# A change to a kernel

A Trainium2 kernel in Tile. Each change is traced through the code before it is run; then its result is given, and at the end why.

## The inputs

From the reference program:

~~~python
D_MODEL = 1024
BATCH = 1
SEQ = 256
DEPTH = 1
HEAD_DIM = 64
MOBA_HEADS = 8
MOBA_BLOCK = 256
MOBA_TOPK = 3
MOBA_Q_CHUNK = 8
DSA_HEADS = 8
DSA_TOPK = 256
DSA_Q_CHUNK = 16
IDX_HEADS = 8
IDX_DIM = 64
MEM_LEN = 256
X_HEADS = 4
X_HEAD_DIM = 128
ROPE_THETA = 10000.0
RMS_EPS = 1e-6
N_BRANCH = 3
MOBA_W = MOBA_HEADS * HEAD_DIM
DSA_W = DSA_HEADS * HEAD_DIM
X_W = X_HEADS * X_HEAD_DIM
IN_SIZES = (MOBA_W, MOBA_W, MOBA_W, MOBA_W, DSA_W, DSA_W, DSA_W, DSA_W,
            IDX_HEADS * IDX_DIM, IDX_DIM, IDX_HEADS, X_W, X_W, N_BRANCH * D_MODEL)
IN_WIDTH = 4 * MOBA_W + 4 * DSA_W + IDX_HEADS * IDX_DIM + IDX_DIM + IDX_HEADS + 2 * X_W + N_BRANCH * D_MODEL
kernel_name = 'hybrid_moba_dsa_xattn_gated_block'
NEG_INF = -jnp.inf
_drawn_inputs = setup_inputs
def setup_inputs(seed: int = 0) -> dict:
    key = jax.random.key(seed)
    ks = jax.random.split(key, 12)
    f32 = jnp.float32
    nrm = lambda k, shape, s: jax.random.normal(k, shape, f32) * s
    return {
        'x': nrm(ks[0], (BATCH, SEQ, D_MODEL), 1.0),
        'mem': nrm(ks[1], (BATCH, MEM_LEN, D_MODEL), 1.0),
        'g_in': 1.0 + nrm(ks[2], (DEPTH, D_MODEL), 0.02),
        'w_in': nrm(ks[3], (DEPTH, D_MODEL, IN_WIDTH), D_MODEL ** -0.5),
        'b_merge': nrm(ks[4], (DEPTH, N_BRANCH * D_MODEL), 0.1),
        'g_mem': 1.0 + nrm(ks[5], (DEPTH, D_MODEL), 0.02),
        'w_mem_kv': nrm(ks[6], (DEPTH, D_MODEL, 2 * X_W), D_MODEL ** -0.5),
        'w_up_moba': nrm(ks[7], (DEPTH, MOBA_W, D_MODEL), MOBA_W ** -0.5),
        'w_up_dsa': nrm(ks[8], (DEPTH, DSA_W, D_MODEL), DSA_W ** -0.5),
        'w_up_cross': nrm(ks[9], (DEPTH, X_W, D_MODEL), X_W ** -0.5),
        'w_out': nrm(ks[10], (DEPTH, D_MODEL, D_MODEL), D_MODEL ** -0.5),
        'g_final': 1.0 + nrm(ks[11], (D_MODEL,), 0.02),
    }
def setup_inputs(seed=0):
    import zlib
    import numpy as np
    out = dict(_drawn_inputs(seed))
    spreads = {}
    factors = {'g_in': 5.924, 'b_merge': 8.0, 'g_mem': 8.0, 'g_final': 2.828}
    for name, (base, spread) in spreads.items():
        noise = np.random.default_rng([zlib.crc32(name.encode()), seed]).standard_normal(out[name].shape)
        drawn = base * np.exp(spread * noise) if base else spread * noise
        out[name] = __import__('jax').numpy.asarray(drawn.astype(out[name].dtype))
    for name, factor in factors.items():
        out[name] = (out[name] * factor).astype(out[name].dtype)
    return out
~~~

## The kernel

This version passes the check below. Parts that the changes do not touch are left out, as marked.

~~~python
from collections import defaultdict
from contextlib import ExitStack, nullcontext
import concourse.bass as bass
import concourse.tile as tile
from concourse import mybir
from concourse._compat import with_exitstack
F32 = mybir.dt.float32
F32R = mybir.dt.float32r
AF = mybir.ActivationFunctionType
OP = mybir.AluOpType
AX = mybir.AxisListType
P = 128
S = 256
D = 1024
NK = D // P
NH = 8
HD = 64
XH = 4
TOPK = 64
EPS = 1e-6
NEG = -1e30
TAKEN = -3e38
IN_BLOCKS = [
# ... lines 24 to 43 left out
IN_BLOCKS = [
    (name + suffix, part)
    for name, parts in IN_BLOCKS
    for suffix, part in (
        (("", [(parts[0][0], P)]), ("+", [(parts[0][0] + P, P)]))
        if sum(c for _, c in parts) == 2 * P else (("", parts),)
    )
]
SPLIT_AHEAD = 3
LOAD_AHEAD = 6
WRAW = 4
WARM = 9
HALVED = 2
ORDER = (
    "mk0", "mk1", "i0", "dq0", "xq0", "i1", "dq1", "dk0", "dk1", "xk0", "xq1", "dv", "xk1",
    "xv", "mg0", "mg1", "dg0", "dg1", "xg0", "xg1", "l10", "l01", "l00", "u00", "l02", "u10",
    "l20", "l03", "u01", "u02", "l21", "u03", "u20", "l11", "u11", "l22", "l23", "u21", "l12",
    "l13", "u12", "u13", "u23", "u22",
)
LOAD_ROWS = -2
X_STATS = 6
IDX = (27, 29, 33.5)
TURNS = (('mq', 8.5, 15.5), ('mk', 13.5, 20.5), ('dq', 27, 30), ('dk', 34, 37.5))
M_PAIRS = ((23, 25.5), (24, 27.5), (26.5, 29.5), (29.5, 31.5))
D_PAIRS = ((43.5, 47.5), (47.5, 49), (52, 53.5), (54.5, 55.5))
X_HEADS = ((41.5, 44), (44.5, 46.5), (49, 51), (50.5, 52.5))
GATES = 59.5
LO_BEHIND = {29: "mpl0"}
MEM = (2, 7, 11, 15, 21.5)
def block_places(blocks, nk):
    places, at = {}, 0
    for name, parts in blocks:
        n = sum(c for _, c in parts)
        places[name] = (at, n)
        at += P * nk * n
    return places
class Steps:
    def __init__(self):
        self.steps = []
        self.side = defaultdict(list)
        self.first = {}
        self.end = {}
    def add(self, load, mm):
        self.steps.append((load, mm))
    def at(self, step, fn, *args):
        self.side[step].append((fn, args))
@with_exitstack
def hybrid_layer_kernel(
# ... lines 92 to 104 left out
):
    nc = tc.nc
    const = ctx.enter_context(tc.tile_pool(name="const", bufs=1))
    raws = ctx.enter_context(tc.tile_pool(name="raws", bufs=4))
    ws = ctx.enter_context(tc.tile_pool(name="ws", bufs=SPLIT_AHEAD + 2))
    work = ctx.enter_context(tc.tile_pool(name="work", bufs=2))
    keep = ctx.enter_context(tc.tile_pool(name="keep", bufs=1))
    psum = ctx.enter_context(tc.tile_pool(name="psum", bufs=1, space=bass.MemoryType.PSUM))
# ... lines 113 to 115 left out
    at = plan.at
    def k4(nm, dt=F32):
        return keep.tile([P, 4, S], dt, name=nm, tag="t4", bufs=6)
    cst = const.tile([P, 512], F32, name="cst")
    x_first = const.tile([P, S + 2 * NK + 24], F32, name="x_first")
    ones = const.tile([P, P], F32, name="ones")
    eps_t = const.tile([P, 1], F32, name="eps_t")
    tab = const.tile([P, 2, P], F32, name="tab")
    tabT = const.tile([P, 2, S], F32, name="tabT")
    bias_c = const.tile([P, 3 * P], F32, name="bias_c")
    iw = const.tile([P, 2, NH], F32, name="iw")
    rB = const.tile([P, S], F32, name="rB")
    mB = const.tile([P, S], F32, name="mB")
    xs_rstd = const.tile([P, 2], F32, name="xs_rstd")
    ident_r = const.tile([P, P], F32R, name="ident_r")
    x_rstd = const.tile([P, 2], F32, name="x_rstd")
    m_rstd = const.tile([P, 2], F32, name="m_rstd")
# ... lines 133 to 136 left out
    def load_act(src_t, gcol, nm, pair, queue=nc.sync):
        if pair == 0:
            acts[nm, "raw"] = raws.tile([P, NK, S], F32, name=f"{nm}T", tag="xr", bufs=1)
            acts[nm] = [
                keep.tile([P, NK, S], F32R, name=f"{nm}{p}", tag=f"{nm}{p}") for p in ("hi", "lo")
# ... lines 142 to 152 left out
    def split_act(raw, hi, lo, gcol, pair, nm):
        for j in range(2):
            k = 2 * pair + j
            g = x_first[:, S + gcol + k : S + gcol + k + 1]
            src = x_first[:, 0:S] if nm == "x" and k == 0 else raw[:, j, :]
            nc.scalar.activation(hi[:, k, :], src, AF.Copy, scale=g)
            nc.vector.scalar_tensor_tensor(
                lo[:, k, :], src, g, hi[:, k, :].bitcast(F32),
                op0=OP.mult, op1=OP.subtract,
            )
        if nm == "e":
            square_sum(raw, nm, pair)
    def square_sum(raw, nm, pair):
        sq = work.tile([P, 2, S], F32, name=f"{nm}sq{pair}", tag=("nat" if pair == 0 else "gate"),
                       bufs=3)
        nc.scalar.activation(sq, raw, AF.Square)
        if pair == 0:
            acts[nm, "sq"] = sq
        else:
            nc.vector.tensor_tensor(acts[nm, "sq"], acts[nm, "sq"], sq, op=OP.add)
    def row_sums(nm):
        ps = psum.tile([P, 512], F32, name=f"{nm}ss", tag="tp", bufs=1)
        for t in range(2):
            for j in range(2):
                nc.tensor.matmul(
                    ps[:, t : t + 1], acts[nm, "sq"][:, j, t * P : (t + 1) * P], ones[:, 0:1],
                    start=j == 0, stop=j == 1,
                )
        return ps[:, 0:2]
    def rsqrt(r, ss, nm):
        v, sd, e = (work.tile([P, 2], F32, name=f"{nm}n{i}", tag=f"n{i}") for i in range(3))
        nc.vector.tensor_scalar(v, ss, 1.0 / D, EPS, op0=OP.mult, op1=OP.add)
        nc.scalar.activation(sd, v, AF.Sqrt)
        nc.vector.reciprocal(r, sd)
        nc.vector.tensor_tensor(e, r, r, op=OP.mult)
        nc.vector.tensor_tensor(e, e, v, op=OP.mult)
        nc.vector.tensor_scalar(e, e, -0.5, 1.5, op0=OP.mult, op1=OP.add)
        nc.vector.tensor_tensor(r, r, e, op=OP.mult)
    loaded, halves = {}, {}
    last_hi = [None]
    def load_weights(s, j=None, queue=nc.sync):
        src, off, nk_all, n, k0, nk = plan.steps[s][0]
        if not j:
            loaded[s] = raws.tile([P, nk, n], F32, name=f"w{s}r", tag="wraw", bufs=WRAW)
        a, b = (0, nk) if j is None else (j, j + 1)
        v = bass.AP(
            tensor=src.tensor, offset=src.offset + off + (k0 + a) * n,
            ap=[[nk_all * n, P], [1, (b - a) * n]],
        )
        queue.dma_start(loaded[s][:, a:b, :].rearrange("p k n -> p (k n)"), v)
    marks = {}
    def split_weights(s):
        raw = loaded.pop(s)
        shape = list(raw.shape)
        hi = ws.tile(shape, F32R, name=f"w{s}h", tag="whi")
        lo = ws.tile(shape, F32R, name=f"w{s}l", tag="wlo")
        part = 1 if s < HALVED + 2 else shape[1]
        for j in range(0, shape[1], part):
            ks = slice(j, j + part)
            last_hi[0] = nc.scalar.copy(hi[:, ks, :], raw[:, ks, :]).ins
            with tc.issue_after(marks[LO_BEHIND[s]]) if s in LO_BEHIND else nullcontext():
                nc.vector.tensor_sub(lo[:, ks, :], raw[:, ks, :], hi[:, ks, :].bitcast(F32))
        halves[s] = (hi, lo)
    def product(ps, a, b, first, last):
        (ah, al), (bh, bl) = a, b
        nc.tensor.matmul(ps, ah, bh, start=first, stop=False)
        nc.tensor.matmul(ps, ah, bl, start=False, stop=False)
        nc.tensor.matmul(ps, al, bh, start=False, stop=last)
    accs = {}
    def acc_bank(nm):
        tag, bufs = {"mq1": ("sc", 2), "mk0": ("y", 1)}.get(nm[0:3], ("mm", 4))
        return psum.tile([P, 512], F32, name=f"{nm}ps", tag=tag, bufs=bufs)
    def acc_tiles(nm):
        accs[nm] = [acc_bank(f"{nm}_{t}") for t in range(2)]
    def gemm(nm, act, src, place, nk=NK):
        off, n = place
        plan.first[nm] = len(plan.steps)
        for k0 in range(0, nk, 2):
            def mm(w, half, k0=k0):
                if k0 + half == 0:
                    acc_tiles(nm)
                a = act()
                k = k0 + half
                for i, (p, q) in enumerate(((0, 0), (0, 1), (1, 0))):
                    for t in range(2):
                        nc.tensor.matmul(
                            accs[nm][t][:, :n], a[p](k, slice(t * P, (t + 1) * P)),
                            w[q][:, half, :], start=k + i == 0, stop=k + i == nk + 1,
                        )
            plan.add((src, off, nk, n, k0, 2), mm)
        plan.end[nm] = len(plan.steps)
    def products_t(ps, w, act, ks, nk, cols):
        a = act()
        for kk, k in enumerate(ks):
            product(
                ps, (w[0][:, kk, cols], w[1][:, kk, cols]),
                (a[0](k, slice(0, S)), a[1](k, slice(0, S))), k == 0, k == nk - 1,
            )
    def gemm_t(nm, act, src, off):
        plan.first[nm] = len(plan.steps)
        for f in range(2):
            def mm(w, half, f=f):
                if f + half == 0:
                    accs[nm] = acc_bank(nm).rearrange("p (f s) -> p f s", f=2)
                products_t(
                    accs[nm][:, f, :], [p[:, 4 * half : 4 * half + 4, :] for p in w],
                    act, range(4 * half, 4 * half + 4), NK, slice(0, P),
                )
            plan.add((src, off + f * P * NK * P, NK, P, 0, NK), mm)
        plan.end[nm] = len(plan.steps)
    def gemm_u(nm, act, src, off):
        plan.first[nm] = len(plan.steps)
        def mm(w, half):
            if half == 0:
                accs[nm] = acc_bank(nm).rearrange("p (f s) -> p f s", f=2)
            products_t(accs[nm][:, half, :], w, act, range(4), 4, slice(half * P, half * P + P))
        plan.add((src, off, 4, 2 * P, 0, 4), mm)
        plan.end[nm] = len(plan.steps)
    def gemm_kv(nm, off):
        for k0 in range(0, NK, 4):
            def mm(w, half, k0=k0):
                if k0 + half == 0:
                    accs[nm] = [acc_bank(f"{nm}_{f}")[:, 0:S] for f in range(2)]
                for f in range(2):
                    products_t(
                        accs[nm][f], [p[:, 2 * half : 2 * half + 2, :] for p in w], act_m,
                        range(k0 + 2 * half, k0 + 2 * half + 2), NK, slice(f * P, f * P + P),
                    )
            plan.add((w_kv, off, NK, 2 * P, k0, 4), mm)
        plan.end[nm] = len(plan.steps)
    def gemm_k(nm, act, src, place):
        off, n = place
        for k0 in range(0, NK, 2):
            def mm(w, half, k0=k0):
                if k0 + half == 0:
                    for hf in range(2):
                        accs[f"{nm}{hf}"] = [acc_bank(f"{nm}{hf}_{f}")[:, 0:S] for f in range(2)]
                for f in range(4):
                    products_t(
                        accs[f"{nm}{f // 2}"][f % 2], [p[:, half : half + 1, :] for p in w],
                        act, (k0 + half,), NK, slice(f * P, f * P + P),
                    )
            plan.add((src, off, NK, n, k0, 2), mm)
    def blocks_of(pair):
        return [lambda k, c, p=p: p[:, k, c] for p in pair]
    def act_x():
        return blocks_of(acts["x"])
    def act_m():
        return blocks_of(acts["e"])
    gated_y, u_split = {}, {}
    gemm("mv", act_x, w_in, in_places["mv"])
    gemm_k("mq", act_x, w_in, in_places["mq"])
    plan.steps = [plan.steps[4 * b + r] for r in range(4) for b in range(2)]
    plan.end.update({"mv": 7, "mq": 8, "mq0": 8, "mq1": 8})
    for nm in ORDER:
        if nm in ("i0", "i1", "dv"):
            gemm(nm, act_x, w_in, in_places[nm])
        elif nm == "xv":
            gemm(nm, act_m, w_kv, (P * NK * 512, 512))
        elif nm[0:2] == "xk":
            gemm_kv(nm, P * NK * 256 * int(nm[2]))
        elif nm[0] == "u":
            b, c = int(nm[1]), int(nm[2])
# ... lines 316 to 319 left out
    def rope(z, nh, t, r, nm):
        w = nh * HD
        t1 = work.tile([P, 512], F32, name=f"{nm}t1", tag="t1")
        t2 = work.tile([P, 512], F32, name=f"{nm}t2", tag="t2")
# ... lines 324 to 336 left out
    def nat_tile(nm):
        return work.tile([P, 512], F32, name=nm, tag="nat", bufs=3)
    idx = {}
    def idx_evac0():
        for t in range(2):
            idx["nat", t] = nat_tile(f"iq{t}")
            z = accs["i0"][t]
            rope(z[:, 0:256], 4, t, idx["nat", t][:, 0:256], f"i0{t}")
            nc.vector.tensor_scalar(
                iw[:, t, :], z[:, 256:264], x_rstd[:, t : t + 1], float(NH**-0.5),
                op0=OP.mult, op1=OP.mult,
            )
    def idx_evac1():
        for t in range(2):
            z = accs["i1"][t]
            rope(z[:, 0:256], 4, t, idx["nat", t][:, 256:512], f"i1{t}")
            ik = work.tile([P, HD], F32, name=f"ik{t}", tag="ik")
            rope(z[:, 256:320], 1, t, ik, f"ik{t}")
            qs = idx["qs", t] = k4(f"iqs{t}", F32R).rearrange("p a b -> p (a b)").rearrange(
                "p (h d) -> p h d", h=NH
            )
            ks = work.tile([P, 2, P], F32R, name=f"iks{t}", tag="iks")
            q3 = idx["nat", t].rearrange("p (h d) -> p h d", h=NH)
            nc.scalar.copy(qs[:, :, 0:HD], q3)
            nc.vector.tensor_sub(qs[:, :, HD:P], q3, qs[:, :, 0:HD].bitcast(F32))
            nc.scalar.copy(ks[:, 0, 0:HD], ik)
            nc.vector.tensor_sub(ks[:, 0, HD:P], ik, ks[:, 0, 0:HD].bitcast(F32))
            nc.gpsimd.tensor_copy(ks[:, 1, 0:HD], ks[:, 0, HD:P])
            nc.gpsimd.tensor_copy(ks[:, 1, HD:P], ks[:, 0, 0:HD])
            idx["ks", t] = ks
    def idx_transpose(t):
        if t == 0:
            idx["q"] = [k4(f"iqT{j}", F32R) for j in range(2)]
            idx["k"] = keep.tile([P, 2, S], F32R, name="ikT", tag="ikT")
            for nm in ("sel", "acc", "wk"):
                idx[nm] = keep.tile([P, 3 * P], F32, name=nm, tag=nm)
        tok = slice(t * P, (t + 1) * P)
        for j in range(2):
            tp = psum.tile([P, 4, P], F32R, name=f"iqt{t}{j}", tag="sc", bufs=2)
            for g in range(4):
                nc.tensor.transpose(tp[:, g, :], idx["qs", t][:, 4 * j + g, :], ident_r)
            nc.scalar.copy(idx["q"][j][:, :, tok], tp)
        tp = psum.tile([P, 2, S], F32R, name=f"ikt{t}", tag="tp", bufs=1)
        for j in range(2):
            nc.tensor.transpose(tp[:, j, 0:P], idx["ks", t][:, j, :], ident_r)
        nc.vector.tensor_copy(idx["k"][:, :, tok], tp[:, :, 0:P])
    PARTS = ((0, slice(0, P)), (1, slice(P, 3 * P)))
    def scores(tiles, nm, b):
        q, k = ([big[nm + x, p] for p in range(2)] for x in "qk")
        for q0, c, n in ((0, 0, P), (P, P, S)):
            for i, (qp, kp) in enumerate(((0, 0), (0, 1), (1, 0))):
                for e in range(2):
                    own = slice(HD * e, HD * e + HD)
                    nc.tensor.matmul(
                        tiles[e][:, c : c + n], q[qp][own, b, q0 : q0 + P], k[kp][own, b, 0:n],
                        start=i == 0, stop=i == 2,
                    )
    def idx_head(g):
        lg = psum.tile([P, 512], F32, name=f"lg{g}", tag="sc", bufs=2)
        q = idx["q"][g // 4][:, g % 4, :]
        for q0, q1, c, n in ((0, P, 0, P), (P, S, P, S)):
            for j in range(2):
                nc.tensor.matmul(
                    lg[:, c : c + n], q[:, q0:q1], idx["k"][:, j, 0:n], start=j == 0, stop=j == 1
                )
        rl = work.tile([P, 3 * P], F32, name=f"rl{g}", tag="ms")
        nc.scalar.activation(rl, lg[:, : 3 * P], AF.Relu, scale=HD**-0.5)
        acc = idx["acc"]
        for t, c in PARTS:
            nc.vector.scalar_tensor_tensor(
                acc[:, c], rl[:, c], iw[:, t, g : g + 1], (bias_c if g == 0 else acc)[:, c],
                op0=OP.mult, op1=OP.add,
            )
    def idx_round(r):
        src, wk = idx["acc" if r == 0 else "wk"], idx["wk"]
        m8 = [work.tile([P, 8], F32, name=f"m8_{r}{t}", tag="m8", bufs=4) for t in range(2)]
        for t, c in PARTS:
            nc.vector.max(m8[t], src[:, c])
        for t, c in PARTS:
            nc.vector.match_replace(
                out=wk[:, c], in_to_replace=m8[t], in_values=src[:, c], imm_value=TAKEN
            )
    def idx_select():
        sel = idx["sel"]
        nc.vector.tensor_scalar(sel, idx["wk"], TAKEN / 2, NEG, op0=OP.is_gt, op1=OP.mult)
        nc.vector.tensor_add(sel, sel, bias_c)
    big = {}
    def qk_evac(nm, hf):
        if hf == 0:
            big[nm] = k4(f"{nm}T")
        dst, z = big[nm][:, 2 * hf : 2 * hf + 2, :], accs[f"{nm}{hf}"]
        if nm == "mq":
            for f in range(2):
                nc.scalar.copy(dst[:, f, :], z[f])
        else:
            nc.scalar.copy(dst, z)
    def qk_swap(nm):
        sw = work.tile([P, 4, S], F32, name=f"{nm}sw", tag="sw", bufs=1)
        for p in range(0, P, 32):
            nc.sync.dma_start(sw[p : p + 32], big[nm][p ^ 32 : (p ^ 32) + 32])
        big[nm, "sw"] = sw
    def qk_rope(nm):
        q, sw = big[nm], big.pop((nm, "sw"))
        cos, sin = (tabT[:, j, :].unsqueeze(1).to_broadcast([P, 4, S]) for j in range(2))
        nc.vector.tensor_tensor(q, q, cos, op=OP.mult)
        nc.vector.tensor_tensor(sw, sw, sin, op=OP.mult)
        nc.vector.tensor_tensor(q, q, sw, op=OP.add)
    def qk_halves(nm):
        hi, lo = (
            keep.tile([P, 4, S], F32R, name=f"{nm}{p}", tag=f"{nm[1]}{p}") for p in ("hi", "lo")
        )
        nc.scalar.copy(hi, big[nm])
        nc.vector.tensor_sub(lo, big[nm], hi.bitcast(F32))
        big[nm, 0], big[nm, 1] = hi, lo
    def pair_rows(r):
        return r.unsqueeze(1).to_broadcast([P, 2, S])
    def xk_evac(hf):
        if hf == 0:
            big["xk"] = (k4("xkh", F32R), k4("xkl", F32R))
        kh, kl = (p[:, 2 * hf : 2 * hf + 2, :] for p in big["xk"])
        sk = work.tile([P, 2, S], F32, name=f"xk{hf}", tag="nat", bufs=3)
        for f in range(2):
            nc.vector.tensor_tensor(sk[:, f, :], accs[f"xk{hf}"][f], mB, op=OP.mult)
        nc.scalar.copy(kh, sk)
        nc.vector.tensor_sub(kl, sk, kh.bitcast(F32))
    def xq_evac(hf):
        if hf == 0:
            big["xq"] = raws.tile([P, 2, 4, S], F32R, name="xqT", tag="xr", bufs=1)
        z = accs[f"xq{hf}"]
        qh, ql = (big["xq"][:, p, 2 * hf : 2 * hf + 2, :] for p in range(2))
        nc.scalar.copy(qh, z)
        nc.vector.tensor_sub(ql, z, qh.bitcast(F32))
    def xv_evac():
        big["xv"] = [
            k4(nm, F32R).rearrange("p a b -> p (a b)").rearrange("p (t d) -> p t d", t=2)
            for nm in ("xvh", "xvl")
        ]
        for t in range(2):
            z, r = accs["xv"][t], m_rstd[:, t : t + 1]
            vh, vl = (p[:, t, :] for p in big["xv"])
            nc.scalar.activation(vh, z, AF.Copy, scale=r)
            nc.vector.scalar_tensor_tensor(
                vl, z, r, vh.bitcast(F32), op0=OP.mult, op1=OP.subtract
            )
    def v_evac(nm):
        big[nm] = keep.tile([P, 2, NH, 2, HD], F32R, name=nm, tag="vv")
        for t in range(2):
            z, r = accs[nm][t], x_rstd[:, t : t + 1]
            z = z.rearrange("p (h d) -> p h d", h=NH)
            vh, vl = (big[nm][:, t, :, p, :] for p in range(2))
            nc.scalar.activation(vh, z, AF.Copy, scale=r)
            nc.vector.scalar_tensor_tensor(
                vl, z, r, vh.bitcast(F32), op0=OP.mult, op1=OP.subtract
            )
    prs = {}
    def self_scores(nm, b, bias):
        tiles = [
            psum.tile([P, 512], F32, name=f"{nm}sc{2 * b + e}", tag="sc", bufs=2) for e in range(2)
        ]
        scores(tiles, nm, b)
        for hd, sc in zip((2 * b, 2 * b + 1), tiles):
            ms = work.tile([P, 3 * P], F32, name=f"{nm}ms{hd}", tag="ms")
            st = work.tile([P, 6], F32, name=f"{nm}st{hd}", tag="st", bufs=4)
            pr = work.tile([P, 4 * P], F32, name=f"{nm}pr{hd}", tag="pr", bufs=4)
            for t, c in PARTS:
                nc.vector.tensor_tensor_reduce(
                    out=ms[:, c], in0=sc[:, c], in1=bias()[:, c], op0=OP.add, op1=OP.min,
                    scale=-(HD**-0.5), scalar=3e38, accum_out=st[:, t : t + 1],
                )
                big["last_exp"] = nc.scalar.activation(
                    pr[:, c], ms[:, c], AF.Exp, bias=st[:, t : t + 1], scale=-1.0,
                    accum_out=st[:, 2 + t : 3 + t],
                )
            prs[nm, hd] = (pr, st)
    def self_scale(nm, hd):
        pr, st = prs[nm, hd]
        nc.vector.reciprocal(st[:, 4:6], st[:, 2:4])
        for t, c in PARTS:
            nc.gpsimd.tensor_scalar(
                pr[:, c], pr[:, c], st[:, 4 + t : 5 + t], 1.0, op0=OP.mult, op1=OP.mult
            )
    def self_transpose(nm, hd):
        pr, _ = prs.pop((nm, hd))
        ph, pl = prs[nm, "t", hd] = [
            work.tile([P, 3 * P], F32R, name=f"{nm}p{p}{hd}", tag=f"pt{p}") for p in "hl"
        ]
        tp = psum.tile([P, 512], F32, name=f"{nm}tp{hd}", tag="tp", bufs=1)
        for q in range(3):
            nc.tensor.transpose(tp[:, q * P : (q + 1) * P], pr[:, q * P : (q + 1) * P], ident)
        nc.scalar.copy(ph, tp[:, 0 : 3 * P])
        marks[f"{nm}pl{hd}"] = nc.vector.tensor_sub(pl, tp[:, 0 : 3 * P], ph.bitcast(F32)).ins
    def self_values(nm, hd):
        pt, v = prs.pop((nm, "t", hd)), big[nm + "v"]
# ... lines 530 to 532 left out
        if e == 0:
            big[nm + "ya"] = psum.tile([P, 2, S], F32, name=f"{nm}ya{b}", tag="y", bufs=1)
        ya = big[nm + "ya"][:, e, :]
        for k, o, c in ((0, slice(0, S), slice(0, S)), (1, slice(P, S), slice(S, 3 * P))):
            for i, p in enumerate(pt):
                nc.tensor.matmul(
                    ya[:, o], v[:, k, hd, :, :], p[:, c], start=k + i == 0, stop=k + i == 2
                )
        own, other = (slice(HD * i, HD * i + HD) for i in (e, 1 - e))
        y = big[nm + "y"][own, b, :]
        nc.scalar.copy(y, ya[other, :])
        nc.vector.tensor_tensor(y, y, ya[own, :], op=OP.add)
    def cross_scores(hd):
        sc = psum.tile([P, 2, S], F32, name=f"xsc{hd}", tag="sc", bufs=2)
        kT = [p[:, hd, :] for p in big["xk"]]
        for t in range(2):
            tok = slice(t * P, (t + 1) * P)
            product(sc[:, t, :], [big["xq"][:, p, hd, tok] for p in range(2)], kT, True, True)
        st = work.tile([P, 6], F32, name=f"xst{hd}", tag="st", bufs=4)
        nc.vector.tensor_reduce(st[:, 0:2], sc, axis=AX.X, op=OP.max, negate=True)
        nc.vector.tensor_tensor(st[:, 0:2], st[:, 0:2], xs_rstd, op=OP.mult)
        pr = work.tile([P, 4 * P], F32, name=f"xpr{hd}", tag="pr", bufs=4)
        pr3 = pr.rearrange("p (t c) -> p t c", t=2)
        for t in range(2):
            big["last_exp"] = nc.scalar.activation(
                pr3[:, t, :], sc[:, t, :], AF.Exp, bias=st[:, t : t + 1],
                scale=xs_rstd[:, t : t + 1], accum_out=st[:, 2 + t : 3 + t],
            )
        prs["x", hd] = (pr3, st)
    def cross_scale(hd):
        pr, st = prs["x", hd]
        nc.vector.reciprocal(st[:, 4:6], st[:, 2:4])
        for t in range(2):
            nc.scalar.activation(
                pr[:, t, :], pr[:, t, :], AF.Copy, scale=st[:, 4 + t : 5 + t]
            )
    def cross_transpose(hd):
        pr, _ = prs["x", hd]
        tp = psum.tile([P, 512], F32, name=f"xpt{hd}", tag="tp", bufs=1)
        for k in range(2):
            for t in range(2):
                c = k * S + t * P
                nc.tensor.transpose(tp[:, c : c + P], pr[:, t, k * P : (k + 1) * P], ident)
        ph = work.tile([P, 2, S], F32R, name=f"xph{hd}", tag="t1")
        pl = work.tile([P, 2, S], F32R, name=f"xpl{hd}", tag="gate", bufs=3)
# ... lines 578 to 581 left out
    def cross_values(hd):
        pt = prs.pop(("x", hd))
        if hd == 0:
            big["xy"] = keep.tile([P, NK, S], F32, name="yxT", tag="elo")
        ya = psum.tile([P, 512], F32, name=f"xya{hd}", tag="y", bufs=1)
        fs = slice(hd * P, (hd + 1) * P)
        for k in range(2):
            product(
                ya[:, 0:S], [p[:, k, fs] for p in big["xv"]], [p[:, k, :] for p in pt],
                k == 0, k == 1,
            )
        nc.vector.tensor_copy(big["xy"][:, hd, :], ya[:, 0:S])
    def gate_norm(nm, hf):
        zn = work.tile([P, 2, S], F32, name=f"{nm}zn{hf}", tag="nat", bufs=3)
        nc.vector.tensor_tensor(zn, accs[f"{nm}{hf}"], pair_rows(rB), op=OP.mult)
        big[nm, hf] = zn
    def gate_apply(nm, b, hf, yT):
# ... lines 599 to 603 left out
        sg = work.tile([P, 2, S], F32, name=f"{nm}sg{hf}", tag="t2")
# ... lines 605 to 611 left out
    def logit_evac(b, c):
        z = accs[f"l{b}{c}"]
        gt = work.tile([P, 2, S], F32, name=f"gt{b}{c}", tag="gate", bufs=3)
        nc.vector.tensor_tensor(gt, z, pair_rows(rB), op=OP.mult)
        for f in range(2):
            j = S + 2 * NK + 8 * b + 2 * c + f
            nc.scalar.activation(gt[:, f, :], gt[:, f, :], AF.Sigmoid, bias=x_first[:, j : j + 1])
        gts[b, c] = gt
        if (b, c) == (2, 3):
            nc.scalar.activation(ss[:, 7:8], gt[:, 1, 0:1], AF.Sqrt)
    def up_evac(b, c):
        gt, z = gts.pop((b, c)), accs[f"u{b}{c}"]
        if (b, c) == (0, 0):
            big["u"] = keep.tile([P, NK, S], F32, name="u", tag="ehi")
        u = big["u"][:, 2 * c : 2 * c + 2, :]
        nc.vector.tensor_tensor(u if b == 0 else gt, z, gt, op=OP.mult)
        if b:
            adder = nc.vector if (b, c) == (2, 3) else nc.gpsimd
            adder.tensor_tensor(u, u, gt, op=OP.add)
    def u_halves(c):
        us = k4(f"us{c}", F32R)
        u = big["u"][:, 2 * c : 2 * c + 2, :]
        nc.scalar.copy(us[:, 0:2, :], u)
        nc.vector.tensor_sub(us[:, 2:4, :], u, us[:, 0:2, :].bitcast(F32))
        u_split[c] = us
    ss = const.tile([P, 8], F32, name="ss")
    def load_tail():
        big["gf"] = gf = work.tile([P, D], F32, name="gf", tag="sw", bufs=1)
        nc.sync.dma_start(
            gf, bass.AP(tensor=g_final.tensor, offset=g_final.offset, ap=[[0, P], [1, D]])
        )
        big["xn"] = keep.tile([P, 2, D], F32, name="xn", tag="elo")
        for t in range(2):
            nc.sync.dma_start(big["xn"][:, t, :], x[t * P : (t + 1) * P, :])
    def out_acc(c, t, lo, hi):
        if lo and ("o", c, t) not in accs:
            accs["o", c, t] = psum.tile([P, 512], F32, name=f"o{c}{t}h", tag="sc", bufs=2)
        return accs["o", c, t][:, 0 : hi - lo] if lo else accs[f"o{c}"][t][:, lo:hi]
    def out_piece(c, t, q, w, lo, hi):
        us = u_split[q]
        tok = slice(t * P, (t + 1) * P)
        for kk in range(2):
            product(
                out_acc(c, t, lo, hi), (us[:, kk, tok], us[:, 2 + kk, tok]),
                (w[0][:, kk, lo:hi], w[1][:, kk, lo:hi]),
                q + kk == 0, (q, kk) == (3, 1),
            )
    def out_evac(c, t, lo, hi, col):
        xs = big["xn"][:, t, c * 512 + lo : c * 512 + hi]
        nc.vector.tensor_add(xs, out_acc(c, t, lo, hi), xs)
        junk = work.tile([P, 512], F32, name=f"junk{t}{c}{lo}", tag="t1")
        nc.scalar.activation(
            junk[:, 0 : hi - lo], xs, AF.Square, accum_out=ss[:, 4 * t + col : 4 * t + col + 1]
        )
        if c == 0:
            nc.gpsimd.tensor_tensor(xs, xs, big["gf"][:, 0:512], op=OP.mult)
    def out_partial(t, n):
        part = ss[:, 4 * t + 3 : 4 * t + 4]
        nc.vector.tensor_reduce(part, ss[:, 4 * t : 4 * t + n], axis=AX.X, op=OP.add)
        nc.vector.tensor_scalar(part, part, 1.0 / D, EPS, op0=OP.mult, op1=OP.add)
    def out_norm(t, n):
        fs = work.tile([P, 2], F32, name=f"fs{t}", tag="fs")
# ... lines 674 to 680 left out
        nc.scalar.activation(x0, x0, AF.Copy, scale=fs[:, 0:1])
# ... lines 682 to 686 left out
    def out_place(c, q):
        return (w_out, c * P * NK * 512, NK, 512, 2 * q, 2)
    for c in range(2):
        for q in range(2):
            def mm(w, half, c=c, q=q):
                if q + half == 0:
                    acc_tiles(f"o{c}")
                for lo, hi in ((0, 256), (256, 512)) if (c, half) == (1, 1) else ((0, 512),):
                    out_piece(c, half, q, w, lo, hi)
            plan.add(out_place(c, q), mm)
    tail_w = {}
    for c in range(2):
        for q in range(2, 4):
            def mm(w, half, c=c, q=q):
                if half:
                    return
                tail_w[c, q] = w
                out_piece(c, 0, q, w, 0, 512)
                if q == 3:
                    out_evac(c, 0, 0, 512, c)
                    if c == 0:
                        out_partial(0, 1)
                if (c, q) != (1, 3):
                    return
                out_norm(0, 1)
                for lo, hi, cc, col in ((0, 512, 0, 0), (0, 256, 1, 1), (256, 512, 1, 2)):
                    for q2 in range(2, 4):
                        out_piece(cc, 1, q2, tail_w[cc, q2], lo, hi)
                    out_evac(cc, 1, lo, hi, col)
                    if col == 1:
                        out_partial(1, 2)
                out_norm(1, 2)
            plan.add(out_place(c, q), mm)
    at(end["i0"], idx_evac0)
    at(end["i1"], idx_evac1)
    for t in range(2):
        at(IDX[0] + t, idx_transpose, t)
    for g in range(NH):
        at(IDX[1] + g / 2, idx_head, g)
    for r in range(TOPK // 8):
        at(IDX[2] + r, idx_round, r)
    at(IDX[2] + TOPK // 8, idx_select)
    for nm, swap, turn in TURNS:
        for hf in range(2):
            at(end[f"{nm}{hf}"], qk_evac, nm, hf)
        at(swap, qk_swap, nm)
        at(turn, qk_rope, nm)
        at(turn + 0.5, qk_halves, nm)
    at(end["mq"] + 0.5, v_evac, "mv")
    at(end["dv"], v_evac, "dv")
    def attend(nm, starts, bias):
        for b, (s0, s1) in enumerate(starts):
            at(s0, self_scores, nm, b, bias)
            for e in range(2):
                at(s0 + 0.5 + 0.5 * e, self_scale, nm, 2 * b + e)
                at(s1 + e, self_transpose, nm, 2 * b + e)
                at(s1 + 1 + e, self_values, nm, 2 * b + e)
    attend("m", M_PAIRS, lambda: bias_c)
    attend("d", D_PAIRS, lambda: idx["sel"])
    x_rows = []
    def load_rows():
        for t in range(2):
            rows = keep.tile([P, 4, S], F32, name=f"x_rows{t}", tag=("khi", "klo")[t])
            rows = rows.rearrange("p a b -> p (a b)")
            nc.sync.dma_start(rows, x[t * P : (t + 1) * P, :])
            x_rows.append(rows)
    def start_stats():
        sums = work.tile([P, 2], F32, name="xss", tag="xss", bufs=1)
        for t in range(2):
            junk = work.tile([P, D], F32, name=f"xjunk{t}", tag="sw", bufs=1)
            nc.scalar.activation(junk, x_rows[t], AF.Square, accum_out=sums[:, t : t + 1])
        rsqrt(x_rstd, sums, "x")
        nc.vector.tensor_scalar_mul(xs_rstd, x_rstd, float(P**-0.5))
        nc.vector.tensor_copy(ident_r, ident)
        for t in range(2):
            nc.vector.tensor_scalar_mul(tab[:, t, :], tab0[:, t, :], x_rstd[:, t : t + 1])
    def make_bias():
        nc.gpsimd.memset(bias_c[:, P : 2 * P], 0.0)
        nc.gpsimd.tensor_copy(bias_c[:, 0:P], causal)
        nc.gpsimd.tensor_copy(bias_c[:, 2 * P : 3 * P], causal)
    def rstd_rows(rstd, dst, nm):
        tp = psum.tile([P, 512], F32, name=f"{nm}t", tag="tp", bufs=1)
        for t in range(2):
            nc.tensor.transpose(
                tp[:, t * P : (t + 1) * P], rstd[:, t : t + 1].to_broadcast([P, P]), ident
            )
        nc.vector.tensor_copy(dst, tp[:, 0:S])
# ... lines 774 to 782 left out
    def mem_load(pair):
        mem_split[pair] = load_act(memT, NK, "e", pair)
    for pair, s0 in enumerate(MEM[0:4]):
        at(s0, mem_load, pair)
        at(s0 + 3, lambda p=pair: mem_split[p]())
    def mem_stats():
        rsqrt(m_rstd, row_sums("e"), "e")
    at(MEM[4], mem_stats)
    at(MEM[4] + 2, rstd_rows, m_rstd, mB, "mB")
    for hf in range(2):
# ... lines 793 to 795 left out
    for hd, (h0, h1) in enumerate(X_HEADS):
# ... lines 797 to 800 left out
    for b, nm in enumerate(("mg", "dg", "xg")):
        for hf in range(2):
# ... lines 803 to 815 left out
    warm = psum.tile([P, 512], F32, name="warm", tag="tp", bufs=1)
    for _ in range(WARM):
        nc.tensor.matmul(warm[:, 0:P], ones, ones, start=True, stop=True)
    first = [load_act(xT, 0, "x", 0)]
# ... lines 820 to 823 left out
    def load_late():
        with tc.issue_after(last_hi[0]):
            load_weights(3, queue=nc.scalar)
            first.append(load_act(xT, 0, "x", 2, nc.scalar))
        load_weights(4)
        load_weights(5)
        first.append(load_act(xT, 0, "x", 3))
# ... lines 831 to 852 left out
def kernel(x, mem, g_in, w_in, b_merge, g_mem, w_mem_kv, w_up_moba, w_up_dsa, w_up_cross, w_out,
# ... lines 854 to 857 left out
    def rows(w):
        return np.asarray(w).reshape(-1, P, w.shape[-1]).transpose(1, 0, 2)
    def blocks(w, parts):
        r = rows(w)
        return [
            np.concatenate([r[:, :, a : a + n] for a, n in p], axis=2).reshape(-1) for p in parts
        ]
# ... lines 865 to 872 left out
    half = np.tile(np.concatenate([-sin.T, sin.T]), (2, 1))
    consts[:, 512:1024] = np.concatenate([np.tile(cos.T, (4, 1)), half], axis=1)
# ... lines 875 to 899 left out
    args = [
        nc.dram_tensor(n, a.shape, mybir.dt.from_np(a.dtype), kind="ExternalInput").ap()
        for n, a in arrays.items()
    ]
    args.append(nc.dram_tensor("out", (S, D), F32, kind="ExternalOutput").ap())
# ... lines 905 to 909 left out
~~~

## The check

Each version is built for the chip and then run in the instruction-level simulator with its race detector on. The run must end, and the outputs must be finite and agree with the reference within bounds. A version can fail by a data race, a semaphore race, a deadlock, NaN or inf, wrong values, a read of memory that it has not written, or a refusal by the build. The simulator fills memory that was never written with NaN and refuses most reads of bytes that still belong to an earlier tile. Tile gives a tile its slot at its first write; tiles of one tag take their slots in the order in which the code first writes them, while other ready work may be reordered; a deadlock over slots is found when the kernel is built. The race detector takes semaphore waits and drains, with what follows from them, as order. Queue order serves between TensorE's matmuls and transposes, except in the row-tile case below; on another engine it does not order a compute instruction's write after an earlier compute instruction's read, whatever the distance. It also counts as data races, when nothing orders them, two engines on one PSUM bank and 32-partition quadrant, reads included; two matmuls from different row tiles of one tiling mode into one bank and quadrant; and two Pool instructions in which different Q7 cores both read or both write the same 16 partitions, the cores being counted from each operand's start partition. A wait on an engine's compute instruction covers its earlier compute instructions. Most reads of SBUF or PSUM bytes last written under another tensor's name are refused, padding included.

## Change 1, to the kernel above

~~~diff
--- before.py
+++ after.py
@@ -62,11 +62,11 @@
 )
 LOAD_ROWS = -2
 X_STATS = 6
-IDX = (27, 29, 33.5)
+IDX = (26, 29.5, 34)
 TURNS = (('mq', 8.5, 15.5), ('mk', 13.5, 20.5), ('dq', 27, 30), ('dk', 34, 37.5))
-M_PAIRS = ((23, 25.5), (24, 27.5), (26.5, 29.5), (29.5, 31.5))
-D_PAIRS = ((43.5, 47.5), (47.5, 49), (52, 53.5), (54.5, 55.5))
-X_HEADS = ((41.5, 44), (44.5, 46.5), (49, 51), (50.5, 52.5))
+M_HEADS = ((23, 25.5, 26.5, 27.5, 28.5), (28.5, 31, 32, 33, 34))
+D_HEADS = ((43.5, 47.5, 48.5, 49, 50), (52, 53.5, 54.5, 55.5, 56.5))
+X_HEADS = ((41.5, 44), (45, 46.5), (49, 51), (50.5, 52.5))
 GATES = 59.5
 LO_BEHIND = {29: "mpl0"}
 MEM = (2, 7, 11, 15, 21.5)
@@ -213,15 +213,17 @@
             with tc.issue_after(marks[LO_BEHIND[s]]) if s in LO_BEHIND else nullcontext():
                 nc.vector.tensor_sub(lo[:, ks, :], raw[:, ks, :], hi[:, ks, :].bitcast(F32))
         halves[s] = (hi, lo)
-    def product(ps, a, b, first, last):
+    def product(ps, a, b, first, last, shared=False):
         (ah, al), (bh, bl) = a, b
-        nc.tensor.matmul(ps, ah, bh, start=first, stop=False)
-        nc.tensor.matmul(ps, ah, bl, start=False, stop=False)
-        nc.tensor.matmul(ps, al, bh, start=False, stop=last)
+        nc.tensor.matmul(ps, ah, bh, start=first, stop=False, skip_group_check=shared)
+        nc.tensor.matmul(ps, ah, bl, start=False, stop=False, skip_group_check=shared)
+        nc.tensor.matmul(ps, al, bh, start=False, stop=last, skip_group_check=shared)
     accs = {}
     def acc_bank(nm):
-        tag, bufs = {"mq1": ("sc", 2), "mk0": ("y", 1)}.get(nm[0:3], ("mm", 4))
+        tag, bufs = {"mq1": ("sc", 3), "mk0": ("y", 1), "o1_": ("sc", 3)}.get(nm[0:3], ("mm", 3))
         return psum.tile([P, 512], F32, name=f"{nm}ps", tag=tag, bufs=bufs)
+    def pair_bank(nm):
+        return acc_bank(nm).rearrange("p (f s) -> p f s", f=2)
     def acc_tiles(nm):
         accs[nm] = [acc_bank(f"{nm}_{t}") for t in range(2)]
     def gemm(nm, act, src, place, nk=NK):
@@ -241,19 +243,20 @@
                         )
             plan.add((src, off, nk, n, k0, 2), mm)
         plan.end[nm] = len(plan.steps)
-    def products_t(ps, w, act, ks, nk, cols):
+    def products_t(ps, w, act, ks, nk, cols, f=None):
         a = act()
         for kk, k in enumerate(ks):
             product(
                 ps, (w[0][:, kk, cols], w[1][:, kk, cols]),
-                (a[0](k, slice(0, S)), a[1](k, slice(0, S))), k == 0, k == nk - 1,
+                (a[0](k, slice(0, S)), a[1](k, slice(0, S))), k == 0 and not f, k == nk - 1,
+                f is not None,
             )
     def gemm_t(nm, act, src, off):
         plan.first[nm] = len(plan.steps)
         for f in range(2):
             def mm(w, half, f=f):
                 if f + half == 0:
-                    accs[nm] = acc_bank(nm).rearrange("p (f s) -> p f s", f=2)
+                    accs[nm] = pair_bank(nm)
                 products_t(
                     accs[nm][:, f, :], [p[:, 4 * half : 4 * half + 4, :] for p in w],
                     act, range(4 * half, 4 * half + 4), NK, slice(0, P),
@@ -264,7 +267,7 @@
         plan.first[nm] = len(plan.steps)
         def mm(w, half):
             if half == 0:
-                accs[nm] = acc_bank(nm).rearrange("p (f s) -> p f s", f=2)
+                accs[nm] = pair_bank(nm)
             products_t(accs[nm][:, half, :], w, act, range(4), 4, slice(half * P, half * P + P))
         plan.add((src, off, 4, 2 * P, 0, 4), mm)
         plan.end[nm] = len(plan.steps)
@@ -272,11 +275,11 @@
         for k0 in range(0, NK, 4):
             def mm(w, half, k0=k0):
                 if k0 + half == 0:
-                    accs[nm] = [acc_bank(f"{nm}_{f}")[:, 0:S] for f in range(2)]
+                    accs[nm] = pair_bank(nm)
                 for f in range(2):
                     products_t(
-                        accs[nm][f], [p[:, 2 * half : 2 * half + 2, :] for p in w], act_m,
-                        range(k0 + 2 * half, k0 + 2 * half + 2), NK, slice(f * P, f * P + P),
+                        accs[nm][:, f, :], [p[:, 2 * half : 2 * half + 2, :] for p in w], act_m,
+                        range(k0 + 2 * half, k0 + 2 * half + 2), NK, slice(f * P, f * P + P), f,
                     )
             plan.add((w_kv, off, NK, 2 * P, k0, 4), mm)
         plan.end[nm] = len(plan.steps)
@@ -286,11 +289,11 @@
             def mm(w, half, k0=k0):
                 if k0 + half == 0:
                     for hf in range(2):
-                        accs[f"{nm}{hf}"] = [acc_bank(f"{nm}{hf}_{f}")[:, 0:S] for f in range(2)]
+                        accs[f"{nm}{hf}"] = pair_bank(f"{nm}{hf}")
                 for f in range(4):
                     products_t(
-                        accs[f"{nm}{f // 2}"][f % 2], [p[:, half : half + 1, :] for p in w],
-                        act, (k0 + half,), NK, slice(f * P, f * P + P),
+                        accs[f"{nm}{f // 2}"][:, f % 2, :], [p[:, half : half + 1, :] for p in w],
+                        act, (k0 + half,), NK, slice(f * P, f * P + P), f % 2,
                     )
             plan.add((src, off, NK, n, k0, 2), mm)
     def blocks_of(pair):
@@ -372,34 +375,47 @@
                 idx[nm] = keep.tile([P, 3 * P], F32, name=nm, tag=nm)
         tok = slice(t * P, (t + 1) * P)
         for j in range(2):
-            tp = psum.tile([P, 4, P], F32R, name=f"iqt{t}{j}", tag="sc", bufs=2)
+            tp = psum.tile([P, 4, P], F32R, name=f"iqt{t}{j}", tag="sc", bufs=3)
             for g in range(4):
                 nc.tensor.transpose(tp[:, g, :], idx["qs", t][:, 4 * j + g, :], ident_r)
             nc.scalar.copy(idx["q"][j][:, :, tok], tp)
-        tp = psum.tile([P, 2, S], F32R, name=f"ikt{t}", tag="tp", bufs=1)
-        for j in range(2):
-            nc.tensor.transpose(tp[:, j, 0:P], idx["ks", t][:, j, :], ident_r)
-        nc.vector.tensor_copy(idx["k"][:, :, tok], tp[:, :, 0:P])
+        if t == 1:
+            return
+        tp = psum.tile([P, 2, S], F32R, name="ikt", tag="tp", bufs=1)
+        for u in range(2):
+            for j in range(2):
+                nc.tensor.transpose(tp[:, j, u * P : u * P + P], idx["ks", u][:, j, :], ident_r)
+        nc.vector.tensor_copy(idx["k"], tp)
     PARTS = ((0, slice(0, P)), (1, slice(P, 3 * P)))
-    def scores(tiles, nm, b):
+    def scores(nm, g):
         q, k = ([big[nm + x, p] for p in range(2)] for x in "qk")
-        for q0, c, n in ((0, 0, P), (P, P, S)):
-            for i, (qp, kp) in enumerate(((0, 0), (0, 1), (1, 0))):
-                for e in range(2):
-                    own = slice(HD * e, HD * e + HD)
-                    nc.tensor.matmul(
-                        tiles[e][:, c : c + n], q[qp][own, b, q0 : q0 + P], k[kp][own, b, 0:n],
-                        start=i == 0, stop=i == 2,
-                    )
+        late = [
+            psum.tile([P, 2, S], F32, name=f"{nm}sl{g}{e}", tag="sc", bufs=3) for e in range(2)
+        ]
+        early = psum.tile([P, 2, 2, P], F32, name=f"{nm}se{g}", tag="sc", bufs=3)
+        for turn in range(2):
+            for u in range(2):
+                for i, (qp, kp) in enumerate(((0, 0), (0, 1), (1, 0))):
+                    for e in (1, 0):
+                        own, b = slice(HD * e, HD * e + HD), 2 * g + u
+                        if turn == e:
+                            out, q0, n = late[e][:, u, :], P, S
+                        else:
+                            out, q0, n = early[:, u, e, :], 0, P
+                        nc.tensor.matmul(
+                            out, q[qp][own, b, q0 : q0 + P], k[kp][own, b, 0:n],
+                            start=i == 0, stop=i == 2,
+                        )
+        return [(early[:, u, e, :], late[e][:, u, :]) for u in range(2) for e in range(2)]
     def idx_head(g):
-        lg = psum.tile([P, 512], F32, name=f"lg{g}", tag="sc", bufs=2)
+        lg = psum.tile([P, 512], F32, name=f"lg{g}", tag="sc", bufs=3)
         q = idx["q"][g // 4][:, g % 4, :]
         for q0, q1, c, n in ((0, P, 0, P), (P, S, P, S)):
             for j in range(2):
                 nc.tensor.matmul(
                     lg[:, c : c + n], q[:, q0:q1], idx["k"][:, j, 0:n], start=j == 0, stop=j == 1
                 )
-        rl = work.tile([P, 3 * P], F32, name=f"rl{g}", tag="ms")
+        rl = work.tile([P, 4 * P], F32, name=f"rl{g}", tag="pr", bufs=6)[:, 0 : 3 * P]
         nc.scalar.activation(rl, lg[:, : 3 * P], AF.Relu, scale=HD**-0.5)
         acc = idx["acc"]
         for t, c in PARTS:
@@ -425,11 +441,7 @@
         if hf == 0:
             big[nm] = k4(f"{nm}T")
         dst, z = big[nm][:, 2 * hf : 2 * hf + 2, :], accs[f"{nm}{hf}"]
-        if nm == "mq":
-            for f in range(2):
-                nc.scalar.copy(dst[:, f, :], z[f])
-        else:
-            nc.scalar.copy(dst, z)
+        nc.scalar.copy(dst, z)
     def qk_swap(nm):
         sw = work.tile([P, 4, S], F32, name=f"{nm}sw", tag="sw", bufs=1)
         for p in range(0, P, 32):
@@ -455,8 +467,7 @@
             big["xk"] = (k4("xkh", F32R), k4("xkl", F32R))
         kh, kl = (p[:, 2 * hf : 2 * hf + 2, :] for p in big["xk"])
         sk = work.tile([P, 2, S], F32, name=f"xk{hf}", tag="nat", bufs=3)
-        for f in range(2):
-            nc.vector.tensor_tensor(sk[:, f, :], accs[f"xk{hf}"][f], mB, op=OP.mult)
+        nc.vector.tensor_tensor(sk, accs[f"xk{hf}"], pair_rows(mB), op=OP.mult)
         nc.scalar.copy(kh, sk)
         nc.vector.tensor_sub(kl, sk, kh.bitcast(F32))
     def xq_evac(hf):
@@ -489,22 +500,17 @@
                 vl, z, r, vh.bitcast(F32), op0=OP.mult, op1=OP.subtract
             )
     prs = {}
-    def self_scores(nm, b, bias):
-        tiles = [
-            psum.tile([P, 512], F32, name=f"{nm}sc{2 * b + e}", tag="sc", bufs=2) for e in range(2)
-        ]
-        scores(tiles, nm, b)
-        for hd, sc in zip((2 * b, 2 * b + 1), tiles):
-            ms = work.tile([P, 3 * P], F32, name=f"{nm}ms{hd}", tag="ms")
-            st = work.tile([P, 6], F32, name=f"{nm}st{hd}", tag="st", bufs=4)
-            pr = work.tile([P, 4 * P], F32, name=f"{nm}pr{hd}", tag="pr", bufs=4)
-            for t, c in PARTS:
+    def self_scores(nm, g, bias):
+        for hd, parts in enumerate(scores(nm, g), 4 * g):
+            st = work.tile([P, 6], F32, name=f"{nm}st{hd}", tag="st", bufs=6)
+            pr = work.tile([P, 4 * P], F32, name=f"{nm}pr{hd}", tag="pr", bufs=6)
+            for (t, c), sc in zip(PARTS, parts):
                 nc.vector.tensor_tensor_reduce(
-                    out=ms[:, c], in0=sc[:, c], in1=bias()[:, c], op0=OP.add, op1=OP.min,
+                    out=pr[:, c], in0=sc, in1=bias()[:, c], op0=OP.add, op1=OP.min,
                     scale=-(HD**-0.5), scalar=3e38, accum_out=st[:, t : t + 1],
                 )
                 big["last_exp"] = nc.scalar.activation(
-                    pr[:, c], ms[:, c], AF.Exp, bias=st[:, t : t + 1], scale=-1.0,
+                    pr[:, c], pr[:, c], AF.Exp, bias=st[:, t : t + 1], scale=-1.0,
                     accum_out=st[:, 2 + t : 3 + t],
                 )
             prs[nm, hd] = (pr, st)
@@ -543,15 +549,15 @@
         nc.scalar.copy(y, ya[other, :])
         nc.vector.tensor_tensor(y, y, ya[own, :], op=OP.add)
     def cross_scores(hd):
-        sc = psum.tile([P, 2, S], F32, name=f"xsc{hd}", tag="sc", bufs=2)
+        sc = psum.tile([P, 2, S], F32, name=f"xsc{hd}", tag="sc", bufs=3)
         kT = [p[:, hd, :] for p in big["xk"]]
         for t in range(2):
             tok = slice(t * P, (t + 1) * P)
             product(sc[:, t, :], [big["xq"][:, p, hd, tok] for p in range(2)], kT, True, True)
-        st = work.tile([P, 6], F32, name=f"xst{hd}", tag="st", bufs=4)
+        st = work.tile([P, 6], F32, name=f"xst{hd}", tag="st", bufs=6)
         nc.vector.tensor_reduce(st[:, 0:2], sc, axis=AX.X, op=OP.max, negate=True)
         nc.vector.tensor_tensor(st[:, 0:2], st[:, 0:2], xs_rstd, op=OP.mult)
-        pr = work.tile([P, 4 * P], F32, name=f"xpr{hd}", tag="pr", bufs=4)
+        pr = work.tile([P, 4 * P], F32, name=f"xpr{hd}", tag="pr", bufs=6)
         pr3 = pr.rearrange("p (t c) -> p t c", t=2)
         for t in range(2):
             big["last_exp"] = nc.scalar.activation(
@@ -645,7 +651,7 @@
             nc.sync.dma_start(big["xn"][:, t, :], x[t * P : (t + 1) * P, :])
     def out_acc(c, t, lo, hi):
         if lo and ("o", c, t) not in accs:
-            accs["o", c, t] = psum.tile([P, 512], F32, name=f"o{c}{t}h", tag="sc", bufs=2)
+            accs["o", c, t] = psum.tile([P, 512], F32, name=f"o{c}{t}h", tag="sc", bufs=3)
         return accs["o", c, t][:, 0 : hi - lo] if lo else accs[f"o{c}"][t][:, lo:hi]
     def out_piece(c, t, q, w, lo, hi):
         us = u_split[q]
@@ -735,14 +741,14 @@
     at(end["mq"] + 0.5, v_evac, "mv")
     at(end["dv"], v_evac, "dv")
     def attend(nm, starts, bias):
-        for b, (s0, s1) in enumerate(starts):
-            at(s0, self_scores, nm, b, bias)
-            for e in range(2):
-                at(s0 + 0.5 + 0.5 * e, self_scale, nm, 2 * b + e)
-                at(s1 + e, self_transpose, nm, 2 * b + e)
-                at(s1 + 1 + e, self_values, nm, 2 * b + e)
-    attend("m", M_PAIRS, lambda: bias_c)
-    attend("d", D_PAIRS, lambda: idx["sel"])
+        for g, (s0, *turns) in enumerate(starts):
+            at(s0, self_scores, nm, g, bias)
+            for i, s1 in enumerate(turns):
+                at(s0 + 0.5 + 0.5 * i, self_scale, nm, 4 * g + i)
+                at(s1, self_transpose, nm, 4 * g + i)
+                at(s1 + 1, self_values, nm, 4 * g + i)
+    attend("m", M_HEADS, lambda: bias_c)
+    attend("d", D_HEADS, lambda: idx["sel"])
     x_rows = []
     def load_rows():
         for t in range(2):
~~~

### Trace

1. The diff, hunk by hunk.
- Constants: `IDX` becomes (26, 29.5, 34); `M_HEADS` and `D_HEADS` schedule four heads a group; one `X_HEADS` start moves from 44.5 to 45.
- `product` gains `shared`, passed as `skip_group_check`.
- `acc_bank`: tag "sc" has 3 slots, "mm" 3; "o1_" moves to "sc"; `pair_bank` is new.
- `products_t`: `start` becomes `k == 0 and not f`.
- `gemm_t`, `gemm_u`: use `pair_bank`, same view.
- `gemm_kv`, `gemm_k`: two accumulation groups share one bank.
- `idx_transpose`: returns early for t == 1; one tile "ikt" takes both `ks` tiles and fills all of `idx["k"]`.
- `scores`: tiles `late[0]`, `late[1]`, `early`, all "sc".
- `idx_head`: `rl` moves to tag "pr", 6 slots.
- `qk_evac`, `xk_evac`: one instruction over the pair bank.
- `self_scores`: "ms" is gone; `pr` is written and exponentiated in place; "st" and "pr" have 6 slots.
- `cross_scores`, `out_acc`: slot counts only.
- `attend`: the new schedule.

2. PSUM space. "mm" 3 + "sc" 3 + "y" 1 + "tp" 1 = 8 banks, against 4 + 2 + 1 + 1 = 8 before. `early` is 2·2·128·4 = 2048 bytes and each `late` is 2·256·4 = 2048 bytes, one bank apiece. The count fits.

3. SBUF space per partition. "pr" grows from 4 to 6 slots of 2048 bytes, +4096. "ms" had 2 slots of 1536 bytes, −3072. "st" gains 2 small slots. Growth is about 1 KiB; the total cannot be formed, since tiles are declared in omitted lines.

4. Shared banks in `gemm_kv` and `gemm_k`. Does one group's start clear the other's bits? In `gemm_k` at k = 0, f = 0 writes "mq0"[:, 0] with `start` true on its first matmul. f = 1 has `f % 2` = 1, so `start` is false: its first matmul meets clear bits on columns 256–511 and overwrites, and the next two add. f = 2 and f = 3 do the same in "mq1". For k = 1..7 nothing starts. The Trainium skill, PSUM — Partial Sum Buffer, gives this idiom: start only on the first matmul in the bank, groups on disjoint columns. All 128 partitions are written, so all four quadrants are cleared. `gemm_kv` runs k = 0, 1 of f = 0, then k = 0, 1 of f = 1, under the same rule. In `gemm_t` and `gemm_u`, `f` is None, so `not f` is true and the flags are unchanged.

5. Slots of "mm". In the interleaved opening, mv_0, mv_1 and "mq0" are live together, which is 3 of 3, and "mq1" sits in "sc". At the tail o0_0 and o0_1 are in "mm"; o1_0, o1_1 and the single `o11h` take the 3 "sc" slots. Only (c, t) = (1, 1) reaches `out_acc` with `lo` nonzero, so no fourth tile arises.

6. `idx_transpose`, call order. `at(IDX[0] + t, idx_transpose, t)` places t = 0 at step 26 and t = 1 at step 27. The test is `if t == 1: return`, so the key block runs in the t = 0 call only. It reads `idx["ks", 0]` and `idx["ks", 1]`. Is the second written by then? `idx_evac1` loops `for t in range(2)` and sets both, at `end["i1"]`. Steps: 8 opening, mk0 8–9, mk1 10–11, i0 12–15, dq0 16–17, xq0 18–19, i1 20–23, so `end["i1"]` is 24, before 26. Tag "iks" has the pool's 2 slots, so both are live. The four transposes cover j = 0, 1 and columns 0–255; `tensor_copy(idx["k"], tp)` reads only written bytes. `idx_head(0)` at 29.5 follows both query halves.

7. `scores`, run by hand. `own` is partitions 0–63 for e = 0 and 64–127 for e = 1: two row tiles, K = 64.
- turn 0: e = 1 writes `early[:, u, 1, :]`, e = 0 writes `late[0][:, u, :]`, alternating, for u = 0, 1 and i = 0..2.
- turn 1: e = 1 writes `late[1][:, u, :]`, e = 0 writes `early[:, u, 0, :]`.
At any time each bank has one open group, and each group stops at i = 2 before the next start in that bank. A later start clears bits, not data, so finished blocks survive. The return list orders heads as 4g + 2u + e = 2b + e, matching `enumerate(..., 4 * g)`. The early part is 128 wide and the late part 256, matching `PARTS`. The values are right if the writes are ordered.

8. Are the writes into `early` ordered? Issue order near the turn for g = 0: #11 is e = 1 into `early[:, 1, 1, :]`; #12 is e = 0 into `late[0]`; #13 is e = 1 into `late[1]`; #14 is e = 0 into `early[:, 0, 0, :]`. So #11 from the row tile at 64 and #14 from the row tile at 0 write one bank, on all four quadrants since the output has 128 partitions. The old code gave each e its own tile; that separation is removed. The same PSUM page states that different row tiles may not access one bank together and that software must synchronise them. The check grants queue order between TensorE instructions except across row tiles of one tiling mode in one bank and quadrant, at no stated distance, so #12 and #13 in between give nothing.

9. Could a wait on #13 or #14 supply the order? The bytes of #11 (columns 384–511) and #14 (columns 0–127) are disjoint, so no data dependency joins them; for a shared bank Tile gives two TensorE instructions queue order only. #13 is the first write of `late[1]` and may wait for its slot. That slot's earlier holder is released by ScalarE or VectorE reads of work issued before `scores` began, which do not follow from #11. #14 reads `q[0]` and `k[0]`, written by `qk_halves` before step 23. No printed line makes TensorE wait for #11 to complete. The pair is unordered at step 23, "m" group 0, and again in the other three calls.

10. Slots of "pr", in written order. Heads m0–3 are written at 23; m0–2 are released by transposes at 25.5–27.5. At 28.5 m4–7 join m3: 5 live at most. `rl0` at 29.5 takes a sixth slot at most and is released by VectorE; each `rl` after it reuses a freed slot. At 43.5, x0 and d0–3 make 5; x0 goes at 44, x1 comes at 45. At 52, x3 and d4–7 make 5. The lines scheduling the cross transposes are left out. No cycle shows.

11. In-place `pr`. `tensor_tensor_reduce` has one PSUM input, `sc`, and writes `pr[:, c]`; the Exp reads and writes identical bytes. VectorE alone reads `early` and `late`, so no second engine shares those banks. `idx_select` at 34 + 8 = 42 precedes `self_scores` "d" at 43.5, which reads `idx["sel"]`.

12. `qk_evac` and `xk_evac` now read [P, 2, S] views of fully written banks; `pair_rows(mB)` is an SBUF broadcast beside one PSUM input. Legal.

13. Weighing. Steps 4 to 7 and 10 to 12 close; step 3 leaves a small unsummed space risk. Steps 8 and 9 give one fault, present on every schedule: matmuls of two row tiles write bank `early` with only queue order between them. The build should succeed, and the race detector should report a PSUM bank conflict in the first `scores` call.

Verdict before the run: it fails with a data race (chance of passing: 22 in 100).

### Result

The version failed with a data race.

~~~text
PsumBankConflict: PSUM bank conflict (core 0): PE WRITE(mse0_869) and the earlier PE WRITE(mse0_869) both use PSUM bank 6, partitions 0-31, and nothing orders them: the earlier instruction is PE instruction #446 and engine PE is only synchronized with PE instructions through #417. PSUM collision: two Tensor Engine matmuls from different row tiles (stationary operands at SBUF partitions 64 and 0, tiling mode 64x128) write the same PSUM bank quadrant (partitions 0-127 and 0-127) without ordering. The PE array runs different row tiles of one tiling mode concurrently; on trn2 this is NRT error 1004 (PSUM_COLLISION) at 4 or more fp32 columns per matmul and silently wrong sums at 1-2 columns.
Prior Instruction I-880 :  PE Matmult out=[dt.float32@mse0_869_set+384:[[512, 128], [1, 128]]] in=[dt.float32r@mkhi_812_set+65792:[[1024, 64], [1, 128]], dt.float32r@mqlo_652_set+65792:[[1024, 64], [1, 128]]] start_tensor_calc=False stop_tensor_calc=True tile_size=(64, 128) tile_position=(64, 0) 
Current Instruction I-883 :  PE Matmult out=[dt.float32@mse0_869_set:[[512, 128], [1, 128]]] in=[dt.float32r@mkhi_812_set:[[1024, 64], [1, 128]], dt.float32r@mqhi_651_set:[[1024, 64], [1, 128]]] start_tensor_calc=True stop_tensor_calc=False tile_size=(64, 128) tile_position=(0, 0) 
~~~

## Trying a fix

Steps 8 and 9 found it: I-880 is their #11, from partition 64 at column 384; I-883 is #14, from partition 0 at column 0. Both write `mse0` in bank 6, while PE is synchronized only through #417, short of #446. Each row tile needs its own early bank.

~~~diff
--- before.py
+++ after.py
@@ -393,5 +393,8 @@
             psum.tile([P, 2, S], F32, name=f"{nm}sl{g}{e}", tag="sc", bufs=3) for e in range(2)
         ]
-        early = psum.tile([P, 2, 2, P], F32, name=f"{nm}se{g}", tag="sc", bufs=3)
+        early = [
+            psum.tile([P, 2, S], F32, name=f"{nm}se{g}{e}", tag=tag, bufs=bufs)
+            for e, (tag, bufs) in enumerate((("sc", 3), ("tp", 1)))
+        ]
         for turn in range(2):
             for u in range(2):
@@ -402,10 +405,10 @@
                             out, q0, n = late[e][:, u, :], P, S
                         else:
-                            out, q0, n = early[:, u, e, :], 0, P
+                            out, q0, n = early[e][:, u, 0:P], 0, P
                         nc.tensor.matmul(
                             out, q[qp][own, b, q0 : q0 + P], k[kp][own, b, 0:n],
                             start=i == 0, stop=i == 2,
                         )
-        return [(early[:, u, e, :], late[e][:, u, :]) for u in range(2) for e in range(2)]
+        return [(early[e][:, u, 0:P], late[e][:, u, :]) for u in range(2) for e in range(2)]
     def idx_head(g):
         lg = psum.tile([P, 512], F32, name=f"lg{g}", tag="sc", bufs=3)
~~~

Each `early` bank now has one row tile, and the total stays at eight banks: three `sc` and the one `tp`. The new risk is a `tp` slot deadlock. Every printed `tp` user finishes its reads in the call that writes it, and `self_scores` does too, so none should hold the slot across another. Likely nothing left out differs. A later fault hidden by the first remains possible. Chance of passing: 83 in 100.

The patched version passed the check.

The run confirms the cure in the simulator; the patched version was not run on a chip. Each row tile now has its own banks, with no added order between their matmuls. The patch gives up the three-bank packing: a call takes four, and transposes share the single `tp` slot with it. That `cross_transpose` finishes its reads in its call rested on left-out lines. With the shared `early`, a VectorE read of the e = 1 half before the first e = 0 write into that bank would also give order; that was not run.

## Why change 1 failed

The rule stands in the Trainium skill, PSUM — Partial Sum Buffer: different row tiles must not write one bank and quadrant without synchronisation. Disjoint columns do not lift it. Before the change, `tiles[e]` gave each row tile its own bank.

That page measures a hardware error for such collisions at 4 or more columns, and these have 128. Whether this pair, with two matmuls between them, overlaps on a chip is not run.

The trace in hindsight. Steps 8 and 9 decided it, and both hold: the pair that they named is the pair reported. The claim of step 9 about the other three calls was not run by itself.

Step 6 took two steps each for mk0, mk1, dq0 and xq0, whose dispatch is left out. Step 10 rested on left-out scheduling of the cross heads. Step 11 says that no second engine shares the banks of `early` and `late`, but TensorE writes them; what holds is that VectorE is their only reader.

The failing version was built, which closes the space doubt of step 3. The patched version differs only in `scores`, so the code of steps 4 to 6 and 10 to 12 passes in the simulator, with `scores` as one more user of the `tp` bank that step 2 counted. No second fault showed behind the first.

To carry over. When a change repacks matmul outputs into PSUM tiles, list for each bank the start partitions of the operands that write it. Two row tiles of one tiling mode writing one bank and quadrant need separate tiles, or a wait or an explicit drain; disjoint columns and a few matmuls in between give no order.
